# Modulated block with gated mixing, chunked state-space scan and output projections

A Trainium2 kernel in Tile, and a series of changes to it. Each change is traced through the code, then its result is given.

The prologue normalises the rows of `x`, derives shift and scale from `c` through `ada_w`, and transposes the rows into h, split into high and low `F32R` parts. Most projections of h run on TensorE as sets of seven half-size products `p1` to `p7`, with VectorE and ScalarE forming operand sums, splits and activations, and intermediates go to DRAM tiles such as `s_d`, `ya_d` and `th_d`. The scan walks 32 steps of `order`, each with `fetch`, `mask`, `decay`, `prep` and `front`, on rotating tiles such as "xd", "xe", "bn" and "ea". `pin` keeps loads and matmuls in code order, `link` chains the scan's instructions per engine, and `later` and `run_tasks` place side work between steps. Tile derives all waits and slot reuse; the last phase multiplies by the output weights, adds `x` and normalises.

## The inputs

The reference program's inputs, by name, type and shape:

~~~text
x: float32 [1, 1024, 1024]
c: float32 [1, 1024]
ada_w: float32 [1, 1024, 3072]
ada_b: float32 [1, 3072]
norm_w: float32 [1, 1024]
w_in: float32 [1, 1024, 11296]
gm_ln_w: float32 [1, 1024]
gm_ln_b: float32 [1, 1024]
gm_ws: float32 [1, 8, 128, 128]
gm_bs: float32 [1, 8, 128]
conv_w: float32 [1, 4, 4096]
conv_b: float32 [1, 4096]
dt_bias: float32 [1, 32]
a_log: float32 [1, 32]
d_skip: float32 [1, 32]
ssm_norm_w: float32 [1, 2048]
w_proj_a: float32 [1, 1024, 1024]
w_proj_b: float32 [1, 2048, 1024]
w_out: float32 [1, 1024, 1024]
final_norm_w: float32 [1024]
~~~

## The kernel

This version passes the check below. Parts that the changes do not touch are left out, as marked.

~~~python
from contextlib import ExitStack
import concourse.bass as bass
import concourse.tile as tile
from concourse import mybir
from concourse._compat import with_exitstack
from concourse.masks import make_identity
F32 = mybir.dt.float32
F32R = mybir.dt.float32r
I32 = mybir.dt.int32
AF = mybir.ActivationFunctionType
ALU = mybir.AluOpType
PSUM = bass.MemoryType.PSUM
DRAM = bass.MemoryType.DRAM
P = 128
D = 1024
S = 1024
KT = D // P
NCH = S // P
NG = 8
HPG = 4
NH = 32
HD = 64
EPS = 1e-6
COL_U, COL_V, COL_ZG = 0, 1024, 2048
COL_Z = 3072
COL_XBC = 5120
COL_DT = 9216
COL_GA, COL_GB = 9248, 10272
# ... lines 29 to 35 left out
):
    nc = tc.nc
    V, A, G, PE = nc.vector, nc.scalar, nc.gpsimd, nc.tensor
# ... lines 39 to 42 left out
    dram = ctx.enter_context(tc.tile_pool(name="dram", bufs=1, space=DRAM))
    def dt_(shape, name):
        return dram.tile(shape, F32, name=name, tag=name)
    acs_d = dt_([NG, 4, HPG, 256], "acs_d")
    rs_d = [dt_([1, S], f"rs_d{g}") for g in range(NG)]
    ms_d = [dt_([1, S], f"ms_d{g}") for g in range(NG)]
    v_d = dt_([NG, P, NCH * P], "v_d")
    ya_d = [dt_([P, S], f"ya_d{g}") for g in range(NG)]
    mt_d = [dt_([P, S], f"mt_d{g}") for g in range(NG)]
    yb_d = [dt_([P, S], f"yb_d{n}") for n in range(2 * NG)]
    wo_d = [dt_([P, 7, 512], f"wo_d{k}") for k in range(4)]
    th_d = dt_([2 * D, S], "th_d")
    dt_d = dt_([P, 512], "dt_d")
    wb_d = [dram.tile([P, 5, 2, 512], F32, name=f"wb_d{k}", tag=f"wb_d{k}") for k in range(KT)]
    s_d = [dt_([P, 4, 6, 256], f"s_d{g}") for g in range(NG)]
    const = ctx.enter_context(tc.tile_pool(name="const", bufs=1))
    def cst(shape, name, dt=F32):
        return const.tile(shape, dt, name=name, tag=name)
    edge = ctx.enter_context(tc.tile_pool(name="edge", bufs=1, side="right"))
    def edg(shape, name):
        return edge.tile(shape, F32, name=name, tag=name)
    pin = tc.keep_in_program_order
    def mm(acc, l, r, first=True, last=True):
        pin(PE.matmul(acc, l, r, start=first, stop=last))
    def tp(dst, src, idn):
        pin(PE.transpose(dst, src, idn))
    def f32(t):
        return t.bitcast(F32)
    def load(dst, src):
        pin(nc.sync.dma_start(dst, src))
    def store(dst, src):
        nc.scalar.dma_start(dst, src)
    ident = cst([P, P], "ident")
# ... lines 76 to 108 left out
    hpool = tc.tile_pool(name="hpool", bufs=1, reuse_waits="tile")
    hp = hpool.__enter__()
    BN = ("b11", "t1", "t2", "b22", "t3", "b21", "t4")
    bop = {}
    for nm in BN:
        bop[nm] = [[hp.tile([P, 512], F32R, name=f"{nm}{v}{k}", tag=f"{nm}{v}{k}") for k in range(4)] for v in "hl"]
    KS = (0, 4, 1, 5, 2, 6, 3, 7)
    W0 = 256
    NB0 = 2
    ps0 = tc.tile_pool(name="ps0", bufs=1, space=PSUM)
    psum0 = ps0.__enter__()
    def ax(name, tag="pm"):
        return psum0.tile([P, 512], F32, name=name, tag=tag, bufs=2 if tag == "px" else 1)
    hfs = {}
    def last_split(nm):
        hi, lo, t = bop[nm][0][3], bop[nm][1][3], hfs[{"t1": (3, 0), "t2": (7, 1), "t3": (3, 1), "t4": (7, 0)}[nm]]
        pin(A.copy(hi, t))
        pin(V.tensor_sub(lo, t, f32(hi)))
    def last_sum(i):
        b11, b12, b21, b22 = (hfs[3 + 4 * (j // 2), j % 2] for j in range(4))
        pin(V.tensor_sub(*((b11, b12, b11), (b12, b22, b12), (b22, b22, b11), (b21, b21, b22))[i]))
    w4pool = tc.tile_pool(name="w4pool", bufs=1, side="right", reuse_waits="tile")
    w4p = w4pool.__enter__()
    w4 = [w4p, 6]
    def wide(name, dt=F32):
        return w4[0].tile([P, S], dt, name=name, tag="w4", bufs=w4[1])
    with tc.tile_pool(name="p0", bufs=1, reuse_waits="tile") as p0:
# ... lines 136 to 138 left out
        accw = [psum0.tile([P, 1024], F32, name=f"acc{i}", tag=f"acc{i}") for i in range(NB0)]
        accs = [[t[:, 0:512], t[:, 512:1024]] for t in accw]
        xt = [p0.tile([P, D], F32, name=f"x{t}", tag=f"x{t}") for t in range(NCH)]
        aw, wk = {}, {}
        pms, mds, hhs = {}, {}, {}
        def aw_tile(n):
            return p0.tile([P, KT, 2, P], F32, name=f"aw{n}", tag="aw", bufs=2)
        hf2 = {}
        def hf_tile(k, h):
            if k not in hf2:
                hf2[k] = wide(f"hf{k}")
            return hf2[k][:, h * 512 : (h + 1) * 512]
        aw[0] = aw_tile(0)
        hfs[0, 0] = hf_tile(0, 0)
        pk = p0.tile([P, P], F32, name="pk", tag="pk")
        V.memset(pk, 0.0)
        scz = p0.tile([P, KT, 32], F32, name="scz", tag="scz")
        V.memset(scz, 0.0)
        at = 0
        for src, n in [(c, 8), (norm_w, 8), (ada_b, 24)]:
            load(pk[at : at + n, :], src[0].rearrange("(r q) -> r q", q=P))
            at += n
        def load_aw(n):
            k = KS[n]
            if n:
                aw[n] = aw_tile(n)
            for j in range(2):
                load(aw[n][:, :, j, :],
                     ada_w[:, j * D + k * P : j * D + (k + 1) * P].rearrange("(k p) c -> p k c", p=P))
        def load_w0(n):
            k = KS[n]
            raw = p0.tile([P, W0], F32, name=f"w0r{n}", tag="w0r", bufs=2)
            hi = p0.tile([P, W0], F32R, name=f"w0h{n}", tag="w0h", bufs=2)
            lo = p0.tile([P, W0], F32R, name=f"w0l{n}", tag="w0l", bufs=2)
            load(raw, w_in[k * P : (k + 1) * P, COL_GA : COL_GA + W0])
            wk[n] = (raw, hi, lo)
        def split_w0(n):
            raw, hi, lo = wk[n]
            pin(A.copy(hi, raw))
            pin(V.tensor_sub(lo, raw, f32(hi)))
        def load_x(ts):
            for t in ts:
                load(xt[t], x[t * P : (t + 1) * P, :])
        load_x(range(4))
        load_aw(0)
        load_w0(0)
        load_x(range(4, NCH))
        load_aw(1)
        load_w0(1)
        wd = p0.tile([P, KT, NH], F32, name="wd", tag="wd")
        def late_loads():
            load(wd, w_in[:, COL_DT : COL_DT + NH].rearrange("(k p) c -> p k c", p=P))
        def warm(n):
            for _ in range(n):
                mm(pd[:, 0:P], ident, ones)
        tp(pp[:, 0:P], pk, ident)
        pin(V.tensor_copy(par, pp[:, 0:P]))
        warm(36)
        pin(V.tensor_scalar_add(par[:, 24:32], par[:, 24:32], 1.0))
        pin(A.activation(sc, par[:, 0:8], AF.Tanh, scale=0.5))
        pin(V.scalar_tensor_tensor(sc, sc, 1.0, par[:, 0:8], op0=ALU.add, op1=ALU.mult))
        pin(V.tensor_scalar_mul(sc, sc, 0.5))
        pin(V.tensor_copy(scz[:, :, 0:1], sc.unsqueeze(2)))
        def matvec(n):
            pms[n] = pm = ax(f"pm{n}")
            for i in range(KT):
                q = i % 4
                mm(pm[32 * q : 32 * q + 32, 0:256], scz[:, i, :], aw[n][:, i].rearrange("p j c -> p (j c)"),
                   i < 4, i >= 4)
            row = p0.tile([P, 256], F32, name=f"row{n}", tag="row", bufs=2)
            pin(A.copy(row, pm[:, 0:256]))
            mds[n] = row
        def modulation_product(n):
            pm, row = pms[n], mds[n]
            for j in range(2):
                mm(pm[:, 256 + j : 257 + j], row[:, j * P : (j + 1) * P], ones[:, 0:1])
        def modulation(n):
            k, pm = KS[n], pms[n]
            md = p0.tile([P, 2], F32, name=f"md{n}", tag="md", bufs=3)
            pin(V.tensor_add(md[:, 0:1], pm[:, 256:257], par[:, 16 + k : 17 + k]))
            pin(V.scalar_tensor_tensor(md[:, 1:2], pm[:, 257:258], par[:, 24 + k : 25 + k], par[:, 8 + k : 9 + k],
                                       op0=ALU.add, op1=ALU.mult))
            mds[n] = md
        def transposes(n, h):
            k = KS[n]
            px = pxs[n, h] if n + h == 0 else ax(f"px{n}_{h}", "px")
            for i in range(4):
                tp(px[:, i * P : (i + 1) * P], xt[4 * h + i][:, k * P : (k + 1) * P], ident)
            pxs[n, h] = px
        def rows_of_h(n, h):
            k, md, px = KS[n], mds[n], pxs[n, h]
            if k < 4 and h:
                b12 = wide(f"b12_{k}", F32R)
                hh, hl = b12[:, 0:512], b12[:, 512:1024]
            else:
                nm = ("b11" if k < 4 else ("b21", "b22")[h])
                hh, hl = bop[nm][0][k % 4], bop[nm][1][k % 4]
            if n + h:
                hfs[k, h] = hf_tile(k, h)
            hf = hfs[k, h]
            if n + h:
                for t in (hh, hf):
                    pin(A.activation(t, px, AF.Identity, scale=md[:, 1:2], bias=md[:, 0:1]))
            else:
                pin(V.tensor_scalar(hf, px, md[:, 1:2], md[:, 0:1], op0=ALU.mult, op1=ALU.add))
                pin(V.tensor_copy(hh, hf))
            pin(V.tensor_sub(hl, hf, f32(hh)))
            hhs[n, h] = (hh, hl)
        def t_split(nm, k, t):
            hi, lo = bop[nm][0][k], bop[nm][1][k]
            pin(A.copy(hi, t))
            pin(V.tensor_sub(lo, t, f32(hi)))
        def t_sum(k, i):
            b11, b12, b21, b22 = (hfs[k + 4 * (j // 2), j % 2] for j in range(4))
            a, b, c = ((b11, b12, b11), (b12, b22, b12), (b22, b22, b11), (b21, b21, b22))[i]
            pin(V.tensor_sub(a, b, c))
        def t_part(k, nm):
            t_split(nm, k, hfs[{"t1": (k, 0), "t3": (k, 1), "t2": (k + 4, 1), "t4": (k + 4, 0)}[nm]])
        def first_products(n):
            raw, wh, wl = wk[n]
            for h in halves(n):
                hh, hl = hhs[n, h]
                for lw, r in ((wh, hh), (wl, hh), (wh, hl)):
                    for i, c0 in enumerate((0, P)):
                        mm(accs[i][h], lw[:, c0 : c0 + P], r, n == 0 and lw is wh and r is hh,
                           n == KT - 1 and r is hl)
                        yield
        def dt_products(k):
            for q, (kk, h) in enumerate(((k, 0), (k + 4, 0), (k, 1), (k + 4, 1))):
                mm(pd[32 * q : 32 * q + 32, :], wd[:, kk, :], hfs[kk, h], k == 0, k == 3)
        def halves(n):
            return (0, 1) if KS[n] < 4 or n == 1 else (1, 0)
        sq0 = p0.tile([P, NCH], F32, name="sq0", tag="sq0")
        rs = p0.tile([P, NCH], F32, name="rs", tag="rs")
        junk = p0.tile([P, D], F32, name="junk", tag="junk")
        def square(t):
            pin(A.activation(junk, xt[t], AF.Square, accum_out=sq0[:, t : t + 1]))
        def factors(a, b):
            bs = slice(a, b)
            pin(V.tensor_scalar(sq0[:, bs], sq0[:, bs], 1.0 / D, EPS, op0=ALU.mult, op1=ALU.add))
            pin(G.tensor_tensor(rs[:, bs], sq0[:, bs], nhalf[:, bs], op=ALU.pow))
        def normed(t, half, eng):
            part = xt[t][:, half * 512 : (half + 1) * 512]
            if eng is A:
                pin(A.mul(part, part, rs[:, t : t + 1]))
            else:
                pin(V.tensor_scalar_mul(part, part, rs[:, t : t + 1]))
        def squares(a, b):
            for t in range(a, b):
                square(t)
            factors(a, b)
        squares(0, 3)
        squares(3, 4)
        for half in range(2):
            for t in range(4):
                normed(t, half, V)
        transposes(0, 0)
        split_w0(0)
        matvec(0)
        load_aw(2)
        load_w0(2)
        late_loads()
        transposes(1, 0)
        warm(2)
        modulation_product(0)
        modulation(0)
        rows_of_h(0, 0)
        squares(4, 7)
        for t in (4, 5):
            normed(t, 0, V)
        squares(7, 8)
        for t in (6, 7):
            normed(t, 0, V)
        warm(8)
        start = first_products(0)
        for _ in range(6):
            next(start)
        warm(8)
        for t in (4, 5):
            normed(t, 1, V)
        transposes(0, 1)
        rows_of_h(0, 1)
        warm(2)
        matvec(1)
        split_w0(1)
        for _ in range(2):
            next(start)
        modulation_product(1)
        modulation(1)
        for t in (6, 7):
            normed(t, 1, V)
        rows_of_h(1, 0)
        for _ in start:
            pass
        def prepare(n):
# ... lines 334 to 358 left out
            return {2: lambda: (matvec(n), transposes(n, a)), 7: second}
        def between(n, at):
            if n == KT - 1 and at == 6:
                dt_products(3)
# ... lines 363 to 379 left out
    wpool = tc.tile_pool(name="wpool", bufs=1, reuse_waits="tile")
    wp = wpool.__enter__()
    wspool = tc.tile_pool(name="wspool", bufs=1, reuse_waits="tile")
    wsp = wspool.__enter__()
    gmpool = tc.tile_pool(name="gmpool", bufs=1, side="right", reuse_waits="tile")
    gm = gmpool.__enter__()
    gxpool = tc.tile_pool(name="gxpool", bufs=1, side="right", reuse_waits="tile")
    gx = gxpool.__enter__()
    def first_gate(i):
        sg = wide(f"sg{i}")
        for h in range(2):
            A.activation(sg[:, h * 512 : (h + 1) * 512], accs[i][h], AF.Tanh, scale=0.5)
        later(2 + i, store, th_d[i * P : (i + 1) * P, :], sg)
# ... lines 393 to 413 left out
    def first_dt():
        dtt = wide("dtt")[:, 0:512]
        pin(V.tensor_copy(dtt, pd))
        later(2, store, dt_d, dtt)
    def bank(name):
        if pairs_done:
            pairs_done.append(name)
            if len(pairs_done) % 4 == 2:
                return psum.tile([P, 512], F32, name=name, tag="px", bufs=2)
        return psum.tile([P, 512], F32, name=name, tag="bk", bufs=6)
    tasks = []
    slot = [0]
    def later(delay, f, *a):
        tasks.append((slot[0] + delay, f, a))
    def run_tasks():
        slot[0] += 1
        due = [t for t in tasks if t[0] <= slot[0]]
        for t in due:
            tasks.remove(t)
            t[1](*t[2])
    def wt(name, tag, bufs, dt=F32R):
        return (wsp if tag == "ws" else wp).tile([P, 512], dt, name=name, tag=tag, bufs=bufs)
    def pair_weights(name, c1, c2):
# ... lines 437 to 457 left out
        return ops
    def product(ps, l, bn, first=True):
        (lh, ll), (rh, rl) = l, bop[bn]
        for n, (lw, r) in enumerate(((lh, rh), (lh, rl), (ll, rh))):
# ... lines 462 to 466 left out
    def pair(name, ops, done1, done2, after=None, whole=False):
        keep = pin if name in first_c1 and not p2r else lambda i: i
        after = after or (lambda n: None)
        def out(f, *a):
            with tc.high_priority():
                keep(f(*a))
        def p2():
            pz = bank(f"z{name}")
            product(pz, ops["p2"], "b21")
            out(V.tensor_add, c1[:, 0:512], c1[:, 0:512], pz)
        px = psum.tile([P, 512], F32, name=f"x{name}", tag="px", bufs=2)
# ... lines 478 to 484 left out
        p5 = c2[:, 512:1024] if p2r else gm.tile([P, 512], F32, name=f"p5{name}", tag="p5")
# ... lines 486 to 510 left out
        def p4():
            product(px, ops["p4"], "t4", False)
            out(A.copy, c2[:, 0:512], px)
            done2(c2)
# ... lines 515 to 518 left out
    bsb = gm.tile([P, D], F32, name="bsb", tag="bsb")
    first_c1 = {}
    wst = None
    bst = gx.tile([P, NCH, 2, 6], F32, name="bst", tag="bst")
    mv = gx.tile([P, NCH, 2], F32, name="mv", tag="mv")
    vr = gx.tile([P, 3, NCH], F32, name="vr", tag="vr")
# ... lines 525 to 572 left out
    def dt_part2(dth, adt):
        n = NCH * NH
        pa = bank("pacs")
        mm(pa[:, 0:n], tri, adt)
        mm(pa[:, n : 2 * n], ones, adt)
        V.tensor_scalar_mul(nacs, pa[:, 0:n], -1.0)
        A.activation(cd, pa[:, n : 2 * n], AF.Exp)
        V.tensor_add(dde, pa[:, n : 2 * n], nacs)
        A.activation(dde, dde, AF.Exp)
        V.tensor_mul(dde, dde, dthq)
        later(3, dt_part3)
    def dt_part3():
        act = wide("act")[0:NH, :]
        for q in range(2):
            pt = bank(f"pact{q}")
            for i in range(4):
                ch = q * 4 + i
                tp(pt[0:NH, i * P : (i + 1) * P], nacs[:, ch * NH : (ch + 1) * NH], ident)
            V.tensor_scalar_mul(act[:, q * 512 : (q + 1) * 512], pt[0:NH, :], -1.0)
        for g in range(NG):
            store(acs_d[g].rearrange("s h t -> h s t"),
                  act[HPG * g : HPG * (g + 1), :].rearrange("h (s t) -> h s t", s=4))
# ... lines 595 to 601 left out
    def mix_weights2(wsn):
        nonlocal wst
        wst = gx.tile([P, NG, P], F32, name="wst", tag="wst")
# ... lines 605 to 609 left out
        later(3, mix_weights3)
    def parts_of(src, name):
        hi, lo, one = wide(f"{name}h", F32R), wide(f"{name}l", F32R), wide(f"{name}1", F32R)[:, 0:P]
        V.tensor_copy(one, ones)
        A.copy(hi, src)
        V.tensor_sub(lo, src, f32(hi))
        return one, hi, lo
    def mix_weights3():
        later(2, mix_weights4, *parts_of(wst.rearrange("p a b -> p (a b)"), "ws"))
# ... lines 619 to 629 left out
    def gate_part(ks):
# ... lines 631 to 639 left out
        if ks[-1] == KT - 1:
            gb = gm.tile([P, D], F32, name="gb", tag="bsb")
            load(gb, ada_b[:, 2048:3072].to_broadcast([P, D]))
            later(7, gate_part2, gb)
    def gate_part2(gb):
        later(2, gate_part3, gb, *parts_of(gacc[0], "ga"))
# ... lines 646 to 655 left out
    WO = {"b11": 0, "b21": 1, "b22": 2, "t3": 3, "t1": 4, "t4": 5, "t2": 6}
# ... lines 657 to 670 left out
    def gated_parts(i, r4):
        gated_store(i, r4[:, 1:4], 0, 3)
        later(2, gated_sums, i, r4)
    def gated_sums(i, r4):
        for d, a, b in ((1, 0, 1), (0, 3, 0), (3, 3, 1), (2, 2, 3)):
            V.tensor_sub(r4[:, d], r4[:, a], r4[:, b])
        later(1, gated_store, i, r4, 3, 7)
    def gated_store(i, t, a, b):
        j, q = divmod(i, 2)
        store(wo_d[j][:, a:b, q * 256 : (q + 1) * 256], t)
    WB = {"p5": 0, "p7": 1, "p6": 2, "p3": 3, "p4": 4}
    halves_b = [(k, j) for k in range(KT) for j in range(2)]
    wbr = {}
    def wb_load(i):
        k, j = halves_b[i]
        wbr[i] = raw = pre.tile([P, 4, 2 * P], F32, name=f"wbr{i}", tag="wbr")
        for k0, t in ((k, raw[:, 0:4:3]), (k + KT, raw[:, 1:3])):
            load(t, w_proj_b[k0 * P : (k0 + 1) * P, :].rearrange("p (b j c) -> p j b c", b=2, j=2)[:, j])
    def wb_parts(i, name, at, n, t):
        hl = pre.tile([P, n, 2, 2 * P], F32R, name=f"{name}{at}_{i}", tag=name)
        A.copy(hl[:, :, 0], t)
        later(1, wb_low, i, hl, at, n, t)
    def wb_low(i, hl, at, n, t):
        k, j = halves_b[i]
        V.tensor_sub(hl[:, :, 1], t, f32(hl[:, :, 0]))
        store(wb_d[k][:, at : at + n, :, j * 2 * P : (j + 1) * 2 * P], f32(hl))
    def wb_quarter(i):
        wb_parts(i, "wba", 4, 1, wbr[i][:, 2:3])
        later(1, wb_sums, i)
# ... lines 700 to 708 left out
    def v_block():
        V_OPS = (("p1", "b11", "x"), ("p5", "t1", "y"), ("p6", "t2", "x"), ("p3", "b22", "y"), ("p7", "t3", "x"),
# ... lines 711 to 714 left out
        def quadrant(nm, k):
            r, c = {"11": (0, 0), "21": (0, 1), "22": (4, 1), "12": (4, 0)}[nm]
            w = wt(f"av{nm}_{k}", "ws", 8, F32)
            load(w, w_in[(r + k) * P : (r + k + 1) * P, COL_V + c * 512 : COL_V + (c + 1) * 512])
            return w
        def loads(u):
            nm, k = units[u]
            live[0] += 2 if nm in ("p5", "p7") else 1
            pair_of[u] = [quadrant(q, k) for q in {"p1": ("11",), "p5": ("21", "22"), "p6": ("11",), "p3": ("12",),
                                                    "p7": ("11", "21"), "p2": ("12",), "p4": ("22",)}[nm]]
# ... lines 725 to 747 left out
        def ahead():
            while loaded[0] < len(units) and live[0] + (2 if units[loaded[0]][0] in ("p5", "p7") else 1) <= 8:
                loads(loaded[0])
                loaded[0] += 1
        LEAD = 3
# ... lines 753 to 759 left out
        ps = {"x": [psum.tile([P, 512], F32, name=f"vx{j}", tag="px", bufs=2) for j in range(2)]}
        ps["x"] += [bank(f"vx{j}") for j in (2, 3)]
        res = {}
        def result(nm):
            res[nm] = [wide(f"v{nm}{i}") for i in range(2)]
        def part(nm, j):
            return res[nm][j // 2][:, j % 2 * 512 : (j % 2 + 1) * 512]
# ... lines 767 to 846 left out
    def zg_done(g):
        def done(cz):
            A.activation(cz, cz, AF.Silu)
            V.tensor_mul(vns[g], cz, vns[g])
        return done
    def u_done(g):
        def done(cu):
            A.activation(cu, cu, AF.Gelu_apprx_tanh)
            V.tensor_mul(cu, cu, vns[g])
            store(ya_d[g], cu)
        return done
    def conv_done(i, g, r):
        def done(cc):
            ac = wide(f"ac{i}")
            A.activation(ac, cc, AF.Identity, scale=conv_wt[:, 3, i : i + 1], bias=conv_bt[:, i : i + 1])
            for s in (1, 2, 3):
                V.scalar_tensor_tensor(ac[:, s:], cc[:, : S - s], conv_wt[:, 3 - s, i : i + 1], ac[:, s:],
                                       op0=ALU.mult, op1=ALU.add)
            A.activation(ac, ac, AF.Silu)
            store(s_d[g][:, :, r, :], ac.rearrange("p (s t) -> p s t", s=4))
        return done
    def z_done(g, j):
        def done(cz):
            A.activation(cz, cz, AF.Silu)
            store(s_d[g][:, :, 4 + j, :], cz.rearrange("p (s t) -> p s t", s=4))
        return done
    def gate_done(i):
        def done(cg):
            A.activation(cg, cg, AF.Tanh, scale=0.5)
            store(th_d[i * P : (i + 1) * P, :], cg)
        return done
    def gcol(i):
        return (COL_GA if i < 8 else COL_GB) + (i % 8) * P
# ... lines 880 to 900 left out
    tail = gpairs[5:]
    def fac(t, g, s):
        return t.rearrange("p (c h) -> p c h", h=NH)[:, 2 * s : 2 * s + 2, HPG * g : HPG * (g + 1)]
    NSET = 5
    nstep = [0]
    work, last, posts = [], {}, []
    def link(key, f):
        if key in last:
            with tc.issue_after(last[key]):
                i = f()
        else:
            i = f()
        last[key] = i.ins
        return i
    def beside_step():
        for w in work:
            if w[0] <= slot[0]:
                work.remove(w)
                w[1](*w[2:])
                return
    class Group:
        def __init__(self, g):
            self.g, self.pre, self.st, self.yz, self.y = g, {}, None, {}, {}
        def fetch(self, s):
            g, nm = self.g, f"{self.g}_{s}"
            n = nstep[0] % NSET
            nstep[0] += 1
            pool, b = (p2r, 2) if n < 2 else (p2q, NSET - 2)
            dcy = pool.tile([P, HPG, 2, P], F32, name=f"dcy{nm}", tag="dcy", bufs=b)
            load(dcy.rearrange("p h i l -> p (h i l)"),
                 acs_d[g, s].rearrange("h t -> (h t)").unsqueeze(0).to_broadcast([P, HPG * 256]))
            sl = pool.tile([P, 6, 256], F32, name=f"sl{nm}", tag="sl", bufs=b)
            load(sl, s_d[g][:, s])
            if n < 2:
                ea = p2r.tile([P, 2, 256], F32, name=f"ea{nm}", tag="ea", bufs=2)
            else:
                ea = turn(ea_r, f"ea{nm}", F32).rearrange("p (j t) -> p j t", j=2)
            self.pre[s] = (sl, dcy, ea)
        def mask(self, s):
            sl, dcy, ea = self.pre[s]
            for hh in range(2):
                link("A", lambda: A.activation(ea[hh * HD : (hh + 1) * HD],
                                               dcy.rearrange("p (j e) i l -> p e j (i l)", e=2)[hh * HD : (hh + 1) * HD, hh],
                                               AF.Exp))
            d8 = dcy.rearrange("p h i l -> p (h i) l")
            link("G", lambda: G.affine_select(out=d8, in_=d8, compare_op=ALU.is_ge, fill=-1e30, base=0,
                                pattern=[[0, 2 * HPG], [1, P]], channel_multiplier=-1))
        def decay(self, s):
            dcy, sub = self.pre[s][1], fac(nacs, self.g, s)
            for i in range(2):
                for h in range(HPG):
                    link("A", lambda: A.activation(dcy[:, h, i, :], dcy[:, h, i, :], AF.Exp,
                                                   bias=sub[:, i, h : h + 1]))
        def prep(self, s):
            g, nm = self.g, f"{self.g}_{s}"
            sl, dcy, ea = self.pre[s]
            px, pc = bank(f"px{nm}"), bank(f"pc{nm}")
            for i in range(2):
                tsl = slice(i * P, (i + 1) * P)
                mm(pc[:, i * P : (i + 1) * P], sl[:, 1, tsl], sl[:, 0, tsl])
                tp(pc[:, 256 + i * P : 256 + (i + 1) * P], sl[:, 1, tsl], ident)
                tp(px[:, i * 256 : i * 256 + P], sl[:, 2, tsl], ident)
                tp(px[:, i * 256 + P : i * 256 + 256], sl[:, 3, tsl], ident)
            x4 = px.rearrange("p (i h w) -> p i h w", i=2, h=HPG)
            xs = []
            d3 = dcy.rearrange("p h i l -> p h (i l)")
            link("V", lambda: V.tensor_tensor(d3, d3, pc[:, 0:256].unsqueeze(1).to_broadcast([P, HPG, 256]), op=ALU.mult))
            for v, f in (("xd", dthq), ("xe", dde)):
                t = p2x.tile([P, 512], F32, name=f"{v}{nm}", tag=v, bufs=3)
                link("V", lambda: V.tensor_tensor(t.rearrange("p (i h w) -> p i h w", i=2, h=HPG), x4,
                                    fac(f, g, s).unsqueeze(3).to_broadcast([P, 2, HPG, HD]), op=ALU.mult))
                xs.append(t)
            bn = p2x.tile([P, 256], F32, name=f"bn{nm}", tag="bn", bufs=3)
            link("A", lambda: A.copy(bn, pc[:, 256:512]))
            self.pre[s] = (sl, dcy, bn, xs[0], xs[1], ea)
        def front(self, s):
            g, nm = self.g, f"{self.g}_{s}"
            sl, dcy, bn, xd, xe, ea = self.pre[s]
            yi = bank(f"yi{nm}")
            for i in range(2):
                for h in range(HPG):
                    j, hh = h // 2, h % 2
                    mm(yi[hh * HD : (hh + 1) * HD, j * 256 + i * P : j * 256 + (i + 1) * P],
                       xd[:, i * 256 + h * HD : i * 256 + (h + 1) * HD], dcy[:, h, i, :])
            while posts:
                p, q, sq = posts.pop(0)
                p.post2(q, sq)
            sp = bank(f"sp{nm}")
            two = s < NCH // 2 - 1
            self.sts = [self.st]
            for i in range(2 if two else 1):
                mm(sp[:, i * 256 : (i + 1) * 256], bn[:, i * P : (i + 1) * P], xe[:, i * 256 : (i + 1) * 256])
            self.add_state(s, 0, sp)
            if two:
                self.mul_state(s, 1)
            y1 = turn(y1_r, f"y1{nm}", F32).rearrange("p (j t) -> p j t", j=2)
            for j in range(2):
                link("V", lambda: V.scalar_tensor_tensor(y1[:, j], sl[:, 2 + j], dskt[:, 2 * g + j : 2 * g + j + 1],
                                           yi[:, j * 256 : (j + 1) * 256], op0=ALU.mult, op1=ALU.add))
            self.y[s] = y1
            if two:
                self.add_state(s, 1, sp)
        def mul_state(self, s, i):
            n = order.index((self.g, s))
            self.next = (st1[n % 2], st2[n % 3])[i]
            if self.st is not None:
                v3 = lambda t: t.rearrange("p (h w) -> p h w", h=HPG)
                link("G", lambda: G.tensor_mul(v3(self.next), v3(self.st),
                                 fac(cd, self.g, s)[:, i].unsqueeze(2).to_broadcast([P, HPG, HD])))
# ... lines 1010 to 1028 left out
        def evacuate(self, s, y1, yn):
            g, nm = self.g, f"{self.g}_{s}"
            sl, ea = self.pre[s][0], self.pre[s][5]
            if s % 2 == 0:
                self.yz[s // 2] = p2r.tile([P, 2, 512], F32, name=f"yz{nm}", tag="w4", bufs=4)
# ... lines 1034 to 1036 left out
            link("V", lambda: V.tensor_tensor(m[:, :, t0:], yn.rearrange("p (j l) -> p j l", j=2)[:, :, t0:], ea[:, :, t0:],
                                op=ALU.mult))
            link("G", lambda: G.tensor_add(y1[:, :, t0:], y1[:, :, t0:], m[:, :, t0:]))
            link("G", lambda: G.tensor_mul(yz, y1, sl[:, 4:6]))
        def post(self, q):
            g = self.g
            for j in range(2):
                store(yb_d[2 * g + j][:, q * 512 : (q + 1) * 512], self.yz[q][:, j])
            yz = self.yz[q]
            if g < NG - 2 or q == 0:
                later(8, self.squares, q, [yz[:, j] for j in range(2)])
            else:
                later(3, self.late_squares)
        def late_squares(self):
            self.late = [turn(r, f"lq{self.g}{j}", F32) for j, r in enumerate((ym_r, y1_r))]
            for j in range(2):
                link("A", lambda: A.activation(self.late[j], self.yz[1][:, j], AF.Square))
            later(1, self.late_sum)
        def late_sum(self):
            link("G", lambda: G.tensor_add(self.late[0], self.late[0], self.late[1]))
        def squares(self, q, sq):
            for j in range(2):
                link("A", lambda: A.activation(sq[j], sq[j], AF.Square))
            work.append((slot[0] + 3, self.sum, q, sq))
        def sum(self, q, sq):
            link("G", lambda: G.tensor_add(sq[0], sq[0], sq[1]))
            later(2, posts.append, (self, q, sq[:1]))
        def post2(self, q, sq):
            g = self.g
            late = g >= NG - 2 and q
            pq, row = rows_bank[0](f"pq{g}_{q}"), (cwt, tri)[g % 2]
            for i in range(4):
                mm(pq[32 * i : 32 * i + 32, 0:P], ones[:, 0:32], sq[0][:, i * P : (i + 1) * P])
            keep = pin if late else lambda i: i
            with tc.high_priority():
                keep(V.tensor_scalar(row, pq[:, 0:P], 1.0 / 256, EPS, op0=ALU.mult, op1=ALU.add))
            keep((nc.gpsimd if late else nc.scalar).dma_start(ms_d[g][:, q * 512 : (q + 1) * 512].rearrange("o (i p) -> (o i) p", p=P),
                                     row[0:P:32, :]))
            if q == 1 and not late:
                later(3, self.post3)
        def columns(self):
            return ssq[:, self.g * NCH : (self.g + 1) * NCH]
        def post3(self):
            load(self.columns(), ms_d[self.g].rearrange("o (p c) -> (o p) c", p=P))
            if self.g < NG - 2:
                work.append((slot[0] + 3, self.root))
# ... lines 1083 to 1089 left out
        def post4(self):
            store(rs_d[self.g].rearrange("o (p c) -> (o p) c", p=P), self.columns())
    groups = [Group(g) for g in range(NG)]
    rows_bank = [bank]
    order = [(2 * r + j, s) for r in range(NG // 2) for s in range(4) for j in range(2)]
    done_f, done_m, done_d = [0], [0], [0]
    def fetch(n):
        while done_f[0] < min(n, len(order)):
            g, s = order[done_f[0]]
            groups[g].fetch(s)
            done_f[0] += 1
    def masks(n):
        while done_m[0] < min(n, len(order)):
            g, s = order[done_m[0]]
            groups[g].mask(s)
            done_m[0] += 1
    def decays(n):
        while done_d[0] < min(n, len(order)):
            g, s = order[done_d[0]]
            groups[g].decay(s)
            done_d[0] += 1
    def start_ssd():
        fetch(2)
        for n in range(2):
            later(3 + 5 * n, masks, n + 1)
            later(4 + 5 * n, decays, n + 1)
            g, s = order[n]
            later(13 + n, groups[g].prep, s)
    def stats():
        v_stats()
        mix_load(0)
# ... lines 1121 to 1127 left out
    def take(name, tag=None, dt=F32R):
        return hp.tile([P, 512], dt, name=name, tag=tag or room.pop(0))
    def ring(n):
        return [room.pop(0) for _ in range(n)], [0]
    def turn(r, name, dt=F32R):
        tags, at = r
        at[0] += 1
        return take(name, tags[(at[0] - 1) % len(tags)], dt)
# ... lines 1136 to 1161 left out
    def wa_lows(dd):
        for i, (wh, wl, wr) in enumerate(was[dd]):
            V.tensor_sub(wl, wr, f32(wh))
            was[dd][i] = wh, wl
# ... lines 1166 to 1187 left out
    NPRE = 16
    pre = None
    p2r = ps1 = psum = None
    def open_banks():
        nonlocal ps1, psum
        ps0.__exit__(None, None, None)
        ps1 = tc.tile_pool(name="ps1", bufs=1, space=PSUM, reuse_waits="tile")
        psum = ps1.__enter__()
    v_block()
    ops = pair_weights(*todo[0][:3])
    for n, (name, _, _, d1, d2, g) in enumerate(todo):
        if n == 0:
            later(5, stats)
        if n == NPRE:
            gxpool.__exit__(None, None, None)
            prepool = tc.tile_pool(name="prepool", bufs=1, side="right", reuse_waits="tile")
# ... lines 1204 to 1209 left out
        if n == len(jobs):
# ... lines 1211 to 1215 left out
            p2rpool = tc.tile_pool(name="p2r", bufs=1, side="right", reuse_waits="tile")
# ... lines 1217 to 1221 left out
        if n + 2 == len(todo):
            wspool.__exit__(None, None, None)
            p2xpool = tc.tile_pool(name="p2x", bufs=1, side="right", reuse_waits="tile")
# ... lines 1225 to 1236 left out
    p2qpool = tc.tile_pool(name="p2q", bufs=1, side="right", reuse_waits="tile")
# ... lines 1238 to 1271 left out
    st2 = [pool.tile([P, 256], F32, name=f"st2{i}", tag=f"st{i}") for i, pool in enumerate((p2x, p2q, p2q))]
# ... lines 1273 to 1287 left out
    def draw(n):
        for _ in range(n):
            left[0] -= next(fill, 1) is None
    def item(f, s):
        with tc.high_priority():
            f(s)
        run_tasks()
    def ahead_of(n):
        with tc.high_priority():
            decays(n + 3)
            if n + 1 < len(order) and order[n + 1][1]:
                groups[order[n + 1][0]].mul_state(order[n + 1][1], 0)
            for _ in range(1 if n < 29 else 2):
                beside_step()
            masks(n + 4)
    def step(n, *fs):
        for f in fs:
            item(getattr(groups[order[n][0]], f), order[n][1])
    draw(6)
    for n in range(2):
# ... lines 1308 to 1310 left out
    for n in range(len(order)):
# ... lines 1312 to 1316 left out
        if n == 1:
            draw(4)
        if n + 2 < len(order):
            step(n + 2, "prep")
        fetch(n + 6)
    while tasks or work or posts:
        draw(2)
        run_tasks()
        beside_step()
        while posts:
            p, q, sq = posts.pop(0)
            p.post2(q, sq)
    room.extend(ea_r[0] + [st_tag])
    room.extend(tag for k in range(KT - 2) for tag in ya_tags[k])
    def banks(name, c):
        return [psb.tile([P, 512], F32, name=f"{name}{j}", tag=f"b{c}{j}") for j in range(4)]
    big_r = [0]
    def big(name, dt=F32):
        pool, tag, b = ((p2r, "dcy", 2), (p2q, "dcy", 3), (p2q, "dcy", 3), (p2q, "dcy", 3), (p2r, "w4", 4),
                        (p2r, "w4", 4), (p2r, "dcy", 2), (p2r, "w4", 4), (p2r, "w4", 4))[big_r[0] % 9]
        big_r[0] += 1
        return pool.tile([P, S], dt, name=name, tag=tag, bufs=b)
    tags_of = {}
    def slot_tile(name, dt=F32):
        tag = room.pop(0)
        t = hp.tile([P, 512], dt, name=name, tag=tag)
        tags_of[name] = tag
        return t
    def give(name):
        room.append(tags_of.pop(name))
    n_gate = [0]
    def gate_slot(name):
        n_gate[0] += 1
        pool, tag, b = ((p2x, "xd", 3), (p2x, "xe", 3), (p2r, "ea", 2), (p2x, "xd", 3), (p2x, "xe", 3), (p2x, "xd", 3),
                        (p2x, "xe", 3), (p2r, "ea", 2))[n_gate[0] % 8]
        return pool.tile([P, 512], F32, name=name, tag=tag, bufs=b)
    first, rest = room[:3], room[10:21]
    del room[10:21], room[:3]
    rb_r, bh_r, bl_r = (([first[n]] + [rest.pop(0) for _ in range(c)], [0]) for n, c in enumerate((3, 4, 4)))
    yt, rbs = {}, {}
    def y_load(n, h):
        hs = slice(h * 512, (h + 1) * 512)
        if n % 2 == 0:
            rbs[n // 2, h] = rb = turn(rb_r, f"rb{n}_{h}", F32)
            load(rb, rs_d[n // 2][:, hs].to_broadcast([P, 512]))
        yt[n, h] = t = slot_tile(f"yn{n}_{h}")
        load(t, yb_d[n][:, hs])
    def y_norm(n, h):
        t = yt[n, h]
        V.scalar_tensor_tensor(t, t, snw[:, n : n + 1], rbs[n // 2, h], op0=ALU.mult, op1=ALU.mult)
    units = [(nm, k) for nm in ("p1", "p3", "p6", "p5", "p7", "p2", "p4") for k in range(KT)]
    aops, bops, raws = {}, {}, {}
    fresh = {"p1": (0, 0), "p3": (KT, 1), "p6": (0, 1), "p2": (KT, 0)}
    def loads(u):
        nm, k = units[u]
# ... lines 1372 to 1433 left out
    def place(name):
        if not places and m_sl:
            pool, b = m_sl.pop(0)
            t = pool.tile([P, 3, 512], F32R, name=f"m{name}", tag="sl", bufs=b)
# ... lines 1438 to 1445 left out
    GATES = {"p5": (0, 1), "p7": (4, 1), "p2": (0, 0), "p4": (4, 0)}
# ... lines 1447 to 1475 left out
    def fourth(j):
        s4 = slot_tile(f"s4_{j}")
        V.tensor_sub(s4, raw["a12", j][0], raw["s2", j][0])
        raw["s4", j] = s4, f"s4_{j}"
    wor = {}
    def wo_load(nm, j):
        wor[nm, j] = t = slot_tile(f"wl{nm}{j}", F32R)
        load(f32(t), wo_d[j][:, WO[nm]])
    def wo_split(nm, j):
        hi, t = place(f"wh{nm}{j}"), wor.pop((nm, j))
        A.copy(hi[0], f32(t))
        V.tensor_sub(t, f32(t), f32(hi[0]))
        opb[nm, j] = [hi, (t, f"wl{nm}{j}")]
    rows = {}
    def row_load(t):
        rows[t] = big(f"r{t}")
        load(rows[t], x[t * P : (t + 1) * P, :])
    LEAD, LOAD = 4, 6
    def ahead(u):
        if u + LOAD < len(units):
            loads(u + LOAD)
        if u + LEAD < len(units):
            operands(u + LEAD)
    draw(left[0] - 8)
    groups[6].post2(1, groups[6].late[:1])
    for u in range(LOAD):
# ... lines 1502 to 1504 left out
        if u == 3:
            draw(left[0] - 3)
            groups[7].post2(1, groups[7].late[:1])
    draw(left[0] + 1)
    room.extend(tag for k in (KT - 2, KT - 1) for tag in ya_tags[k])
    for tags, _ in (war_r[0], wah_r[0], wal_r[0], tha_r):
        room.extend(tags)
    ps1.__exit__(None, None, None)
    ps3 = tc.tile_pool(name="ps3", bufs=1, space=PSUM, reuse_waits="tile")
# ... lines 1514 to 1516 left out
    BESIDE = [(j // 2, wo_load, ("b11", j)) for j in range(4)] + [(2 + j, wo_load, ("t1", j)) for j in range(4)]
    BESIDE += [(2 + j, wo_split, ("b11", j)) for j in range(4)]
    BESIDE += [(3 + j, row_load, (j,)) for j in range(5)] + [(j + 4, split, ("s1", j - 1)) for j in (1, 3)]
    for u, (nm, k) in enumerate(units):
        if k == 0:
            if nm == "p1":
                first = {t: psb.tile([P, 512], F32, name=f"{t}p", tag=f"b{t}") for t in ('x0', 'x1', 'x2', 'x3', 'y3', 'y1', 'y2', 'y0')}
# ... lines 1524 to 1570 left out
    def inv_root(n, w):
# ... lines 1572 to 1580 left out
        return y
    def out_products(ps, nm, bn, j, t, cs, first):
        tsl = slice(t * P, (t + 1) * P)
        (ah, al), (bh, bl) = opa[nm, j], [p[0] for p in opb[bn, j]]
        for n, (a, b) in enumerate(((ah, bh), (ah, bl), (al, bh))):
            pin(PE.matmul(ps, a[:, tsl], b[:, cs], start=first and n + j == 0, stop=n == 2 and j == 3,
                          skip_group_check=not first))
    def used(nm, bn, j):
        for p in freed.pop((nm, j)) + opb.pop((bn, j)):
            leave(p)
# ... lines 1591 to 1613 left out
    PRODUCTS = (("a11", "b11", "x", True, 0, 0, False), ("s1", "t1", "y", True, 4, 1, False),
# ... lines 1615 to 1618 left out
    LOADS = {"a11": ("t2",), "s1": ("t3",), "s2": ("t4", "b22"), "s3": ("b21",)}
    SPLITS = {"a11": ("t1",), "s1": ("t2",), "s2": ("t3",), "s3": ("t4", "b22"), "a22": ("b21",)}
# ... lines 1621 to 1664 left out
    def last_add(t, ps, cs, total):
        r = rows[t]
        pin(V.tensor_add(r[:, cs], r[:, cs], ps))
        pin(A.activation(junk[:, cs], r[:, cs], AF.Square, accum_out=total))
# ... lines 1669 to 1703 left out
_INS = ["x", "c", "ada_w", "ada_b", "norm_w", "w_in", "gm_ln_w", "gm_ln_b", "gm_ws", "gm_bs", "conv_w", "conv_b",
        "dt_bias", "a_log", "d_skip", "ssm_norm_w", "w_proj_a", "w_proj_b", "w_out", "final_norm_w"]
_OUTS = [((1, 1024, 1024), "float32")]
def kernel(**inputs):
# ... lines 1708 to 1714 left out
    for name in _INS:
        a = _np.ascontiguousarray(inputs[name])
        arrays[f"in_{name}_dram"] = a
        args.append(nc.dram_tensor(f"in_{name}_dram", a.shape, _mybir.dt.from_np(a.dtype), kind="ExternalInput").ap())
    for i, (shape, dtype) in enumerate(_OUTS):
        dt = _mybir.dt.from_np(_np.dtype(dtype))
        args.append(nc.dram_tensor(f"out_{i}_dram", shape, dt, kind="ExternalOutput").ap())
# ... lines 1722 to 1727 left out
~~~

## The check

Each version is built for the chip and then run in the instruction-level simulator with its race detector on. The run must end, and the outputs must be finite and agree with the reference within bounds. A version can fail by a data race (a PSUM bank conflict among them), a semaphore race, a deadlock, NaN or inf, wrong values, a read of memory that it has not written, or a refusal by the build. The simulator fills memory that was never written with NaN and refuses most reads of bytes that still belong to an earlier tile. Tile gives a tile its slot at its first write; tiles of one tag take their slots in the order in which the code first writes them, while other ready work may be reordered; a deadlock over slots is found when the kernel is built.

## Change 1, to the kernel above

This one passes the check and is taken as given; some later changes start from it.

~~~diff
--- before.py
+++ after.py
@@ -154,10 +154,11 @@
         V.memset(pk, 0.0)
         scz = p0.tile([P, KT, 32], F32, name="scz", tag="scz")
         V.memset(scz, 0.0)
-        at = 0
-        for src, n in [(c, 8), (norm_w, 8), (ada_b, 24)]:
-            load(pk[at : at + n, :], src[0].rearrange("(r q) -> r q", q=P))
-            at += n
+        def load_pk():
+            at = 0
+            for src, n in [(c, 8), (norm_w, 8), (ada_b, 24)]:
+                load(pk[at : at + n, :], src[0].rearrange("(r q) -> r q", q=P))
+                at += n
         def load_aw(n):
             k = KS[n]
             if n:
@@ -179,8 +180,9 @@
         def load_x(ts):
             for t in ts:
                 load(xt[t], x[t * P : (t + 1) * P, :])
+        load_aw(0)
+        load_pk()
         load_x(range(4))
-        load_aw(0)
         load_w0(0)
         load_x(range(4, NCH))
         load_aw(1)
@@ -191,9 +193,9 @@
         def warm(n):
             for _ in range(n):
                 mm(pd[:, 0:P], ident, ones)
+        warm(11)
         tp(pp[:, 0:P], pk, ident)
         pin(V.tensor_copy(par, pp[:, 0:P]))
-        warm(36)
         pin(V.tensor_scalar_add(par[:, 24:32], par[:, 24:32], 1.0))
         pin(A.activation(sc, par[:, 0:8], AF.Tanh, scale=0.5))
         pin(V.scalar_tensor_tensor(sc, sc, 1.0, par[:, 0:8], op0=ALU.add, op1=ALU.mult))
@@ -287,38 +289,54 @@
             for t in range(a, b):
                 square(t)
             factors(a, b)
-        squares(0, 3)
-        squares(3, 4)
-        for half in range(2):
-            for t in range(4):
-                normed(t, half, V)
+        junk2 = wide("junk2")
+        def square_v(t):
+            pin(V.scalar_tensor_tensor(junk2, xt[t], 1.0, xt[t], op0=ALU.mult, op1=ALU.mult,
+                                       accum_out=sq0[:, t : t + 1]))
+        warm(4)
+        square(0)
+        square_v(1)
+        matvec(0)
+        warm(3)
+        modulation_product(0)
+        modulation(0)
+        square(2)
+        factors(0, 3)
+        square_v(3)
+        factors(3, 4)
+        normed(0, 0, A)
+        pin(A.copy(wk[0][1], wk[0][0]))
+        for t in range(1, 4):
+            normed(t, 0, V)
+        pin(V.tensor_sub(wk[0][2], wk[0][0], f32(wk[0][1])))
+        warm(10)
         transposes(0, 0)
-        split_w0(0)
-        matvec(0)
+        rows_of_h(0, 0)
         load_aw(2)
         load_w0(2)
         late_loads()
-        transposes(1, 0)
-        warm(2)
-        modulation_product(0)
-        modulation(0)
-        rows_of_h(0, 0)
-        squares(4, 7)
-        for t in (4, 5):
-            normed(t, 0, V)
-        squares(7, 8)
-        for t in (6, 7):
-            normed(t, 0, V)
-        warm(8)
         start = first_products(0)
         for _ in range(6):
             next(start)
-        warm(8)
+        for t in range(4, 7):
+            square(t)
+        normed(0, 1, V)
+        factors(4, 7)
+        square_v(7)
+        factors(7, 8)
+        normed(4, 0, A)
+        normed(5, 0, A)
+        normed(6, 0, V)
+        normed(1, 1, V)
+        normed(7, 0, V)
+        normed(2, 1, V)
+        normed(3, 1, V)
+        warm(10)
+        transposes(0, 1)
+        rows_of_h(0, 1)
+        transposes(1, 0)
         for t in (4, 5):
             normed(t, 1, V)
-        transposes(0, 1)
-        rows_of_h(0, 1)
-        warm(2)
         matvec(1)
         split_w0(1)
         for _ in range(2):
@@ -1347,12 +1365,13 @@
     n_gate = [0]
     def gate_slot(name):
         n_gate[0] += 1
-        pool, tag, b = ((p2x, "xd", 3), (p2x, "xe", 3), (p2r, "ea", 2), (p2x, "xd", 3), (p2x, "xe", 3), (p2x, "xd", 3),
-                        (p2x, "xe", 3), (p2r, "ea", 2))[n_gate[0] % 8]
+        pool, tag, b = ((p2r, "ea", 2), (p2x, "xe", 3), (p2x, "xd", 3), (p2x, "xe", 3), (p2x, "xd", 3), (p2x, "xe", 3),
+                        (p2x, "xd", 3), (p2r, "ea", 2))[n_gate[0] % 8]
         return pool.tile([P, 512], F32, name=name, tag=tag, bufs=b)
     first, rest = room[:3], room[10:21]
     del room[10:21], room[:3]
-    rb_r, bh_r, bl_r = (([first[n]] + [rest.pop(0) for _ in range(c)], [0]) for n, c in enumerate((3, 4, 4)))
+    rb_r, bh_r, bl_r = ((first[:n] + [rest.pop(0) for _ in range(c)], [0]) for n, c in ((3, 1), (0, 5), (0, 5)))
+    room[:0] = war_r[0][0]
     yt, rbs = {}, {}
     def y_load(n, h):
         hs = slice(h * 512, (h + 1) * 512)
@@ -1363,7 +1382,11 @@
         load(t, yb_d[n][:, hs])
     def y_norm(n, h):
         t = yt[n, h]
-        V.scalar_tensor_tensor(t, t, snw[:, n : n + 1], rbs[n // 2, h], op0=ALU.mult, op1=ALU.mult)
+        f = lambda: V.scalar_tensor_tensor(t, t, snw[:, n : n + 1], rbs[n // 2, h], op0=ALU.mult, op1=ALU.mult)
+        if n < 4 and h == 0:
+            link("V", f)
+        else:
+            f()
     units = [(nm, k) for nm in ("p1", "p3", "p6", "p5", "p7", "p2", "p4") for k in range(KT)]
     aops, bops, raws = {}, {}, {}
     fresh = {"p1": (0, 0), "p3": (KT, 1), "p6": (0, 1), "p2": (KT, 0)}
@@ -1507,7 +1530,7 @@
             groups[7].post2(1, groups[7].late[:1])
     draw(left[0] + 1)
     room.extend(tag for k in (KT - 2, KT - 1) for tag in ya_tags[k])
-    for tags, _ in (war_r[0], wah_r[0], wal_r[0], tha_r):
+    for tags, _ in (wah_r[0], wal_r[0], tha_r):
         room.extend(tags)
     ps1.__exit__(None, None, None)
     ps3 = tc.tile_pool(name="ps3", bufs=1, space=PSUM, reuse_waits="tile")
~~~

## Change 2, on top of change 1

~~~diff
--- before.py
+++ after.py
@@ -598,6 +598,9 @@
         V.tensor_add(dde, pa[:, n : 2 * n], nacs)
         A.activation(dde, dde, AF.Exp)
         V.tensor_mul(dde, dde, dthq)
+        V.tensor_scalar_max(dthq, dthq, 1e-37)
+        A.activation(dthq, dthq, AF.Ln)
+        V.tensor_add(dthq, dthq, nacs)
         later(3, dt_part3)
     def dt_part3():
         act = wide("act")[0:NH, :]
@@ -964,7 +967,7 @@
             link("G", lambda: G.affine_select(out=d8, in_=d8, compare_op=ALU.is_ge, fill=-1e30, base=0,
                                 pattern=[[0, 2 * HPG], [1, P]], channel_multiplier=-1))
         def decay(self, s):
-            dcy, sub = self.pre[s][1], fac(nacs, self.g, s)
+            dcy, sub = self.pre[s][1], fac(dthq, self.g, s)
             for i in range(2):
                 for h in range(HPG):
                     link("A", lambda: A.activation(dcy[:, h, i, :], dcy[:, h, i, :], AF.Exp,
@@ -980,17 +983,16 @@
                 tp(px[:, i * 256 : i * 256 + P], sl[:, 2, tsl], ident)
                 tp(px[:, i * 256 + P : i * 256 + 256], sl[:, 3, tsl], ident)
             x4 = px.rearrange("p (i h w) -> p i h w", i=2, h=HPG)
-            xs = []
+            xr = p2x.tile([P, 512], F32, name=f"xd{nm}", tag="xd", bufs=3)
+            link("A", lambda: A.copy(xr, px))
             d3 = dcy.rearrange("p h i l -> p h (i l)")
             link("V", lambda: V.tensor_tensor(d3, d3, pc[:, 0:256].unsqueeze(1).to_broadcast([P, HPG, 256]), op=ALU.mult))
-            for v, f in (("xd", dthq), ("xe", dde)):
-                t = p2x.tile([P, 512], F32, name=f"{v}{nm}", tag=v, bufs=3)
-                link("V", lambda: V.tensor_tensor(t.rearrange("p (i h w) -> p i h w", i=2, h=HPG), x4,
-                                    fac(f, g, s).unsqueeze(3).to_broadcast([P, 2, HPG, HD]), op=ALU.mult))
-                xs.append(t)
+            xe = p2x.tile([P, 512], F32, name=f"xe{nm}", tag="xe", bufs=3)
+            link("V", lambda: V.tensor_tensor(xe.rearrange("p (i h w) -> p i h w", i=2, h=HPG), x4,
+                                fac(dde, g, s).unsqueeze(3).to_broadcast([P, 2, HPG, HD]), op=ALU.mult))
             bn = p2x.tile([P, 256], F32, name=f"bn{nm}", tag="bn", bufs=3)
             link("A", lambda: A.copy(bn, pc[:, 256:512]))
-            self.pre[s] = (sl, dcy, bn, xs[0], xs[1], ea)
+            self.pre[s] = (sl, dcy, bn, xr, xe, ea)
         def front(self, s):
             g, nm = self.g, f"{self.g}_{s}"
             sl, dcy, bn, xd, xe, ea = self.pre[s]
~~~

The change turns `dthq` into the logarithm of dt plus `nacs`, uses it as the bias in `decay`, and makes the "xd" tile a plain copy of `px`. Two things are to be checked: whether every reader of `dthq` that needs dt itself comes before the overwrite, and whether the exponential in `decay` gives dt times the decay, and zero where the mask filled -1e30.

`dt_part2` takes dt from `dthq` in `V.tensor_mul(dde, dde, dthq)`. The three new lines follow: the clamp, the `AF.Ln` activation and `V.tensor_add(dthq, dthq, nacs)`. All three write `dthq`, which the product reads, so Tile's dependencies keep them after the product and in order. The "xd" product in `prep`, which also needed dt, is deleted, and `decay` reads the finished sum.

`act` is minus the transposed `nacs`, so `dcy` carries acs[l] on every partition j. With bias ln dt[j] - acs[j] the activation gives dt[j]·exp(acs[l] - acs[j]), and `front` multiplies it by raw x[j]; dt has moved from one matmul operand to the other. The clamp at 1e-37 keeps the logarithm above -86, so -1e30 plus the bias stays about -1e30, and its exponential is 0.

`A.copy(xr, px)` needs one of three "xd" slots. `front` reads `xd` ahead of `bn`, and the A chain already waits there for one of three "bn" slots, so the copy closes no circle.

Verdict: it passes the check.

Result: the version passed the check.

## Change 3, on top of change 1

~~~diff
--- before.py
+++ after.py
@@ -180,9 +180,8 @@
         def load_x(ts):
             for t in ts:
                 load(xt[t], x[t * P : (t + 1) * P, :])
+        load_x(range(4))
         load_aw(0)
-        load_pk()
-        load_x(range(4))
         load_w0(0)
         load_x(range(4, NCH))
         load_aw(1)
~~~

The change puts `load_x(range(4))` ahead of `load_aw(0)` and takes out the line `load_pk()` that stood between them. Two things are to be checked: whether `aw[0]` and the first `xt` tiles are loaded before `matvec(0)` and the squares read them, and whether `pk` holds the rows of `c`, `norm_w` and `ada_b` when `tp(pp[:, 0:P], pk, ident)` reads it.

`load` pins the transfers in code order, and Tile makes each reader wait for the tile it reads. `load_x(range(4))` fills `xt[0]` to `xt[3]` and `load_aw(0)` fills both halves of `aw[0]`, all above `square(0)`, `square_v(1)` and `matvec(0)`. The new order changes when these tiles arrive and none of their values.

The three loads into `pk` stand inside `def load_pk():`, and the deleted line was the call that ran them. `V.memset(pk, 0.0)` has written the tile, so `tp(pp[:, 0:P], pk, ident)` reads zeros, not unwritten bytes, and `par` becomes 128 zero columns. Columns 24 to 31 are then raised to 1.

`sc` is formed from columns 0 to 7 and is 0, so `matvec` yields 0 for every `n`. In `modulation` the shift is 0 + 0, and the scale is (0 + 1) times column 8 + k, where `norm_w` belongs, which is 0. `rows_of_h` writes px·0 + 0 = 0 everywhere, so every projection of h starts from zero and the output is finite and wrong.

Verdict: it gives wrong values.

Result: the version gave wrong values.

~~~text
output 0 (1, 1024, 1024): relative error 7.769e-01 (under 2e-2 is asked for); farthest at (0, 64, 588): -0.6647511124610901 for 7.8003692626953125
~~~

## Change 4, on top of change 2

~~~diff
--- before.py
+++ after.py
@@ -963,9 +963,6 @@
                 link("A", lambda: A.activation(ea[hh * HD : (hh + 1) * HD],
                                                dcy.rearrange("p (j e) i l -> p e j (i l)", e=2)[hh * HD : (hh + 1) * HD, hh],
                                                AF.Exp))
-            d8 = dcy.rearrange("p h i l -> p (h i) l")
-            link("G", lambda: G.affine_select(out=d8, in_=d8, compare_op=ALU.is_ge, fill=-1e30, base=0,
-                                pattern=[[0, 2 * HPG], [1, P]], channel_multiplier=-1))
         def decay(self, s):
             dcy, sub = self.pre[s][1], fac(dthq, self.g, s)
             for i in range(2):
@@ -986,7 +983,10 @@
             xr = p2x.tile([P, 512], F32, name=f"xd{nm}", tag="xd", bufs=3)
             link("A", lambda: A.copy(xr, px))
             d3 = dcy.rearrange("p h i l -> p h (i l)")
-            link("V", lambda: V.tensor_tensor(d3, d3, pc[:, 0:256].unsqueeze(1).to_broadcast([P, HPG, 256]), op=ALU.mult))
+            p2 = pc[:, 0:256].rearrange("p (i l) -> p i l", i=2)
+            link("V", lambda: V.tensor_tensor(p2, p2, tri.unsqueeze(1).to_broadcast([P, 2, P]), op=ALU.mult))
+            link("V", lambda: V.scalar_tensor_tensor(d3, d3, 3e38, pc[:, 0:256].unsqueeze(1).to_broadcast([P, HPG, 256]),
+                                op0=ALU.min, op1=ALU.mult))
             xe = p2x.tile([P, 512], F32, name=f"xe{nm}", tag="xe", bufs=3)
             link("V", lambda: V.tensor_tensor(xe.rearrange("p (i h w) -> p i h w", i=2, h=HPG), x4,
                                 fac(dde, g, s).unsqueeze(3).to_broadcast([P, 2, HPG, HD]), op=ALU.mult))
@@ -1084,7 +1084,7 @@
         def post2(self, q, sq):
             g = self.g
             late = g >= NG - 2 and q
-            pq, row = rows_bank[0](f"pq{g}_{q}"), (cwt, tri)[g % 2]
+            pq, row = rows_bank[0](f"pq{g}_{q}"), (cwt, par)[g % 2]
             for i in range(4):
                 mm(pq[32 * i : 32 * i + 32, 0:P], ones[:, 0:32], sq[0][:, i * P : (i + 1) * P])
             keep = pin if late else lambda i: i
~~~

The change drops the `affine_select` on `dcy`, multiplies `pc` by `tri` in PSUM, caps `dcy` at 3e38 in the product, and moves the odd groups' `row` from `tri` to `par`. Two things are to be checked: whether the capped exponential times the masked `pc` is exactly zero wherever the mask applied, and whether `tri` stays intact and `par` is free when `post2` writes it.

`mm(pc[:, i * P : (i + 1) * P], sl[:, 1, tsl], sl[:, 0, tsl])` gives pc[j, l], and `tri`, which makes the running sum in `dt_part2`, is 0 for l < j. The product with `tri` therefore zeroes the right half. The cap, `op0=ALU.min` with 3e38, is also in `prep`, but `decay` runs earlier and writes `dcy` in place with `AF.Exp`.

With `affine_select` gone, that exponential covers all 128 × 128 positions. Its exponent is acs[l] - acs[j] + ln dt[j]; for l < j it undoes the decay of up to 127 tokens and can be large and positive. fp32 exp ends near 88.7, which a mean step of about 0.7 passes within a chunk. `decay` of group 0, s = 0 thus already stores +inf in `dcy`, and the check fails a version for an inf.

Later, in `prep`, the cap would turn +inf into 3e38, and 3e38 times 0 is 0, but the inf is already stored by then. The second place does not cause the failure: `post2` writes 128 columns of `par`, whose printed readers are all in the prologue, and no longer overwrites `tri`.

Verdict: it produces NaN or inf.

Result: the version produced NaN or inf.

~~~text
NonfiniteError: dt.float32@dcy0_0_7908_set+512:[[1024, 128], [1, 128]]_acted has 5331 nonfinite elements, 32.537841796875%
~~~

## Change 5, to the kernel above

~~~diff
--- before.py
+++ after.py
@@ -154,10 +154,11 @@
         V.memset(pk, 0.0)
         scz = p0.tile([P, KT, 32], F32, name="scz", tag="scz")
         V.memset(scz, 0.0)
-        at = 0
-        for src, n in [(c, 8), (norm_w, 8), (ada_b, 24)]:
-            load(pk[at : at + n, :], src[0].rearrange("(r q) -> r q", q=P))
-            at += n
+        def load_pk():
+            at = 0
+            for src, n in [(c, 8), (norm_w, 8), (ada_b, 24)]:
+                load(pk[at : at + n, :], src[0].rearrange("(r q) -> r q", q=P))
+                at += n
         def load_aw(n):
             k = KS[n]
             if n:
@@ -179,8 +180,9 @@
         def load_x(ts):
             for t in ts:
                 load(xt[t], x[t * P : (t + 1) * P, :])
+        load_aw(0)
+        load_pk()
         load_x(range(4))
-        load_aw(0)
         load_w0(0)
         load_x(range(4, NCH))
         load_aw(1)
@@ -191,9 +193,9 @@
         def warm(n):
             for _ in range(n):
                 mm(pd[:, 0:P], ident, ones)
+        warm(22)
         tp(pp[:, 0:P], pk, ident)
         pin(V.tensor_copy(par, pp[:, 0:P]))
-        warm(36)
         pin(V.tensor_scalar_add(par[:, 24:32], par[:, 24:32], 1.0))
         pin(A.activation(sc, par[:, 0:8], AF.Tanh, scale=0.5))
         pin(V.scalar_tensor_tensor(sc, sc, 1.0, par[:, 0:8], op0=ALU.add, op1=ALU.mult))
@@ -206,7 +208,10 @@
                 mm(pm[32 * q : 32 * q + 32, 0:256], scz[:, i, :], aw[n][:, i].rearrange("p j c -> p (j c)"),
                    i < 4, i >= 4)
             row = p0.tile([P, 256], F32, name=f"row{n}", tag="row", bufs=2)
-            pin(A.copy(row, pm[:, 0:256]))
+            if n:
+                pin(A.copy(row, pm[:, 0:256]))
+            else:
+                pin(V.tensor_copy(row, pm[:, 0:256]))
             mds[n] = row
         def modulation_product(n):
             pm, row = pms[n], mds[n]
@@ -241,7 +246,8 @@
                     pin(A.activation(t, px, AF.Identity, scale=md[:, 1:2], bias=md[:, 0:1]))
             else:
                 pin(V.tensor_scalar(hf, px, md[:, 1:2], md[:, 0:1], op0=ALU.mult, op1=ALU.add))
-                pin(V.tensor_copy(hh, hf))
+                pin(A.activation(hh, px, AF.Identity, scale=md[:, 1:2], bias=md[:, 0:1]))
+                pin(V.tensor_sub(wk[0][2], wk[0][0], f32(wk[0][1])))
             pin(V.tensor_sub(hl, hf, f32(hh)))
             hhs[n, h] = (hh, hl)
         def t_split(nm, k, t):
@@ -287,40 +293,47 @@
             for t in range(a, b):
                 square(t)
             factors(a, b)
-        squares(0, 3)
-        squares(3, 4)
-        for half in range(2):
-            for t in range(4):
-                normed(t, half, V)
+        warm(5)
+        for t in range(2):
+            square(t)
+        matvec(0)
+        warm(3)
+        modulation_product(0)
+        modulation(0)
+        square(2)
+        factors(0, 3)
+        square(3)
+        for t in range(3):
+            normed(t, 0, V)
+        factors(3, 4)
+        normed(3, 0, V)
+        warm(9)
         transposes(0, 0)
-        split_w0(0)
-        matvec(0)
+        pin(A.copy(wk[0][1], wk[0][0]))
+        rows_of_h(0, 0)
         load_aw(2)
         load_w0(2)
         late_loads()
-        transposes(1, 0)
-        warm(2)
-        modulation_product(0)
-        modulation(0)
-        rows_of_h(0, 0)
-        squares(4, 7)
-        for t in (4, 5):
-            normed(t, 0, V)
-        squares(7, 8)
-        for t in (6, 7):
-            normed(t, 0, V)
-        warm(8)
+        for t in range(4):
+            normed(t, 1, V)
         start = first_products(0)
         for _ in range(6):
             next(start)
-        warm(8)
+        transposes(1, 0)
+        squares(4, 7)
+        squares(7, 8)
+        for t in range(4, NCH):
+            normed(t, 0, V)
+        warm(12)
+        transposes(0, 1)
+        rows_of_h(0, 1)
         for t in (4, 5):
             normed(t, 1, V)
-        transposes(0, 1)
-        rows_of_h(0, 1)
+        split_w0(1)
         warm(2)
+        for _ in range(2):
+            next(start)
         matvec(1)
-        split_w0(1)
         for _ in range(2):
             next(start)
         modulation_product(1)
~~~

The change reorders the prologue around an earlier `load_aw(0)` and `matvec(0)`, and puts the first weight subtraction and an activation writing `hh` into `rows_of_h(0, 0)`. Two things are to be checked: whether `wk[0][1]` and `wk[0][2]` are written in that order before `first_products(0)` reads them, and whether `transposes(1, 0)` reads normalised columns and leaves `transposes(0, 1)` a "px" slot that can be freed.

`pin(A.copy(wk[0][1], wk[0][0]))` stands just before `rows_of_h(0, 0)`. There `n + h` is 0, so the branch runs `V.tensor_sub(wk[0][2], wk[0][0], f32(wk[0][1]))`, which waits for that copy. `start = first_products(0)` comes later. It yields 2 × 3 × 2 = 12 products; the first six `next(start)` use h = 0 only, and `hhs[0, 1]` is looked up at the seventh, below `rows_of_h(0, 1)`. `load_w0(2)`, which reuses a "w0r" slot, follows both readers of `wk[0][0]`.

`KS[1]` is 4, so `transposes(1, 0)` reads columns 512 to 639 of `xt[0]` to `xt[3]`; the loop of `normed(t, 1, V)` over `range(4)` stands above it. Its tile holds one of two "px" slots. The readers of `pxs[0, 0]`, the `V.tensor_scalar` and the new `A.activation(hh, px, AF.Identity, ...)`, are both in `rows_of_h(0, 0)`, so that bank is released by earlier code. `transposes(0, 1)` gets its slot and reads columns normalised by `for t in range(4, NCH):`.

Verdict: it passes the check.

Result: the version passed the check.

## Change 6, on top of change 1

~~~diff
--- before.py
+++ after.py
@@ -1365,8 +1365,8 @@
     n_gate = [0]
     def gate_slot(name):
         n_gate[0] += 1
-        pool, tag, b = ((p2r, "ea", 2), (p2x, "xe", 3), (p2x, "xd", 3), (p2x, "xe", 3), (p2x, "xd", 3), (p2x, "xe", 3),
-                        (p2x, "xd", 3), (p2r, "ea", 2))[n_gate[0] % 8]
+        pool, tag, b = ((p2x, "xd", 3), (p2x, "xe", 3), (p2r, "ea", 2), (p2x, "xd", 3), (p2x, "xe", 3), (p2x, "xd", 3),
+                        (p2x, "xe", 3), (p2r, "ea", 2))[n_gate[0] % 8]
         return pool.tile([P, 512], F32, name=name, tag=tag, bufs=b)
     first, rest = room[:3], room[10:21]
     del room[10:21], room[:3]
~~~

The change reorders the pools and tags through which `gate_slot` rotates, so that "ea" comes second and seventh among the first eight calls. Two things are to be checked: whether the "ea" slot taken by the second call can be freed by its last reader in `evacuate`, and whether each "xd" and "xe" slot's previous tile has its last reader issued without waiting on the new tile.

`n_gate[0]` is raised before the tuple is indexed, so the first eight calls take xe, ea, xd, xe, xd, xe, ea, xd. That is three "xd", three "xe" and two "ea", exactly the `bufs` of each tag, so each of them meets a tile of the scan. `fetch` puts `ea` in `p2r` when `nstep[0] % NSET` is 0 or 1; the last two of 32 steps there are 30 and 31, which are (6, 3) and (7, 3). The second call waits for the V product in `evacuate` that reads `ea[:, :, t0:]`. The scan's inputs come from `fetch`, and the scan loop and its drain `while tasks or work or posts:` stand above `def gate_slot`, so that reader needs nothing a gate tile feeds.

The last three "xd" and "xe" tiles belong to steps 29 to 31. Their readers are pinned matmuls in `front`, with operands from `prep` and `decay`, earlier code again. From the ninth call on, call k finds a slot once the tiles of its tag up to call k - 8 are released, whatever the order inside the tuple, as in the version before.

Verdict: it passes the check.

Result: the version passed the check.
